# A change to a kernel

A Trainium2 kernel in raw Bass. Each change is traced through the code before it is run; then its result is given, and at the end why.

## The inputs

From the reference program:

~~~python
D_MODEL = 1024
BATCH = 1
SEQ = 256
DEPTH = 2
GRID_W = 64
CTX_LEN = 256
HEAD_DIM = 64
N_SLOTS = D_MODEL // HEAD_DIM
CONV_CH = D_MODEL // 2
CONV_W = 3
NA_HEADS = N_SLOTS // 2
NA_ROWS = 8
NA_COLS = 16
SWA_HEADS = N_SLOTS // 2
SWA_KV_HEADS = max(1, SWA_HEADS // 4)
SWA_WINDOW = 128
BLOCK = 128
DIFF_HEADS = N_SLOTS // 4
D_FF = 256 * math.ceil(8 * D_MODEL / 3 / 256)
N_EXPERTS = 8
TOP_K = 2
D_FF_EXPERT = D_FF // 2
ROPE_THETA = 10000.0
EPS = 1e-6
NEG = -1e30
N_EVEN = (DEPTH + 1) // 2
N_ODD = DEPTH // 2
NA_W = NA_HEADS * HEAD_DIM
EV_Q = 3 * CONV_CH + NA_W
EV_KV = 2 * NA_W
EV_OUT = CONV_CH + NA_W
C_Q = SWA_HEADS * HEAD_DIM
C_KV = SWA_KV_HEADS * HEAD_DIM
D_QK = DIFF_HEADS * 2 * HEAD_DIM
D_V = DIFF_HEADS * 2 * HEAD_DIM
OD_Q = C_Q + D_QK
OD_KV = 2 * C_KV + D_QK + D_V
OD_OUT = C_Q + D_V
NORM_EPS = 1e-6
D_FF_2 = 2816
CONV_CH_2 = 1024
CONV_WIDTH = 31
SSM_D_INNER = 1024
SSM_HEAD_DIM = 64
SSM_HEADS = SSM_D_INNER // SSM_HEAD_DIM
SSM_GROUPS = 2
def setup_inputs(seed=0):
    out = dict(first_inputs(seed))
    for name, value in second_inputs(seed + 1).items():
        if name != "x":
            out[name + "_2"] = value
    return out
def setup_inputs(seed=0):
    import zlib
    import numpy as np
    out = dict(_drawn_inputs(seed))
    spreads = {}
    factors = {'ev_q_g': 8.0,
     'ev_k_g': 8.0,
     'ev_rpb': 8.0,
     'od_cq_g': 8.0,
     'od_ck_g': 8.0,
     'od_sink': 8.0,
     'od_dq_g': 6.592,
     'od_dk_g': 3.808,
     'od_lam_q1': 2.892,
     'od_lam_k2': 4.086,
     'od_subln_g': 3.364,
     'conv_dw_b_2': 2.708,
     'conv_ln_b_2': 5.211,
     'ssm_conv_b_2': 3.173}
    for name, (base, spread) in spreads.items():
        noise = np.random.default_rng([zlib.crc32(name.encode()), seed]).standard_normal(out[name].shape)
        drawn = base * np.exp(spread * noise) if base else spread * noise
        out[name] = jnp.asarray(drawn.astype(out[name].dtype))
    for name, factor in factors.items():
        out[name] = (out[name] * factor).astype(out[name].dtype)
    return out
~~~

## The kernel

This version passes the check below. Parts that the changes do not touch are left out, as marked.

~~~python
from contextlib import ExitStack
import concourse.bass as bass
from concourse import mybir
import numpy as np
F32 = mybir.dt.float32
F32R = mybir.dt.float32r
ACT = mybir.ActivationFunctionType
ALU = mybir.AluOpType
AX = mybir.AxisListType
P = 128
TOK = 256
NT = TOK // P
D = 1024
KD = D // P
N = 512
HD = 64
# ... lines 17 to 21 left out
EXPERTS = 8
# ... lines 23 to 29 left out
        self.turn = None
        self.per = 0
    def at(self, ahead=0):
# ... lines 33 to 51 left out
        self.eng, self.sem, self.plan, self.key, self.n = eng, sem, plan, key, 0
    def put(self, ins, name=None):
        ins.then_inc(self.sem, 1)
        self.n += 1
        for each in name if isinstance(name, tuple) else (name,):
            if each:
                self.plan["new"][each] = (self.key, self.n)
        return ins
    def link(self, ins, name=None):
        self.put(ins, name)
        self.eng.wait_ge(self.sem, self.n)
def constants():
    i = np.arange(P)
    ident = np.eye(P)
    upto = (i[:, None] <= i[None, :]) * 1.0
    after = (i[:, None] > i[None, :]) * 1.0
# ... lines 68 to 73 left out
    before = np.broadcast_to((e[None, :] < e[:, None]).reshape(1, -1) * 1.0, (P, EXPERTS * EXPERTS))
    iota = np.broadcast_to(np.arange(TOK + 1) * 1.0, (P, TOK + 1))
    base = np.concatenate([ident, upto, after, lat, ctx, before, pick, iota], 1)
    tok = np.arange(TOK).reshape(NT, P).T
    key = np.arange(TOK)
    col, kcol = tok % 64, key % 64
    c0 = np.clip(col - 8, 0, 64 - 16)
    near = np.where((kcol >= c0[..., None]) & (kcol < c0[..., None] + 16), 0.0, -1e30)
    band = np.where(np.abs(key - tok[..., None]) <= 128, 0.0, -1e30)
# ... lines 83 to 97 left out
def program(nc, a, out, plan):
# ... lines 99 to 102 left out
    def sem(name):
        if name not in sems:
            sems[name] = ctx.enter_context(nc.semaphore(name))
        return sems[name]
    def sb(name, shape, dt=F32):
        return ctx.enter_context(nc.sbuf_tensor(name, shape, dt))
    h = sb("h", [P, NT, D])
    hc = sb("hc", [P, NT, D])
# ... lines 111 to 122 left out
    ident, upto, after = kb[:, 0:P], kb[:, P:2 * P], kb[:, 2 * P:3 * P]
    pick_lat, pick_ctx = kb[:, 3 * P:4 * P], kb[:, 4 * P:5 * P]
    before = kb[:, 5 * P:5 * P + 64]
# ... lines 126 to 133 left out
    negm = sb("negm", [P, 64])
    den = sb("den", [P, 64])
    mhalf = sb("mhalf", [P, 96])
    few = sb("few", [P, 16])
    seed, epsc, onec, sublng, lame = few[:, 0:2], few[:, 2:3], few[:, 3:4], few[:, 4:5], few[:, 5:9]
# ... lines 139 to 153 left out
        for name, (shape, dt) in parts.items():
# ... lines 155 to 161 left out
    R_E = region("e", p=([P, 2, NT, 6 * N], F32), qT=([P, 4, 2 * TOK], F32), kT=([P, 4, 2 * TOK], F32),
# ... lines 163 to 175 left out
    R_M = region("m", hhi=([P, FT, TOK], F32R), hlo=([P, FT, TOK], F32R), xmhi=([P, NT, D], F32R),
# ... lines 177 to 185 left out
    psum = [ctx.enter_context(nc.psum_tensor(f"bank{i}", [P, N], F32)) for i in range(8)]
    G, U, O, T = psum[0:2], psum[2:4], psum[4:6], psum[6:8]
# ... lines 188 to 212 left out
    class Load:
        def __init__(self, eng):
            self.eng, self.r = eng, Count()
        def unit(self, src, kt, n):
# ... lines 217 to 220 left out
            self.eng.dma_start(to, src).then_inc(sem(f"raw_in{slot}"), 16)
            self.r.n += 1
        def after(self, name):
            if not plan["dry"]:
                key, n = old[name]
                self.eng.wait_ge(sem(f"{key}_done"), n)
# ... lines 227 to 292 left out
        def tile_by_tile(self, xh, xl, k0, kt, n, banks, start, stop, mark=False):
# ... lines 294 to 399 left out
        for at, src in enumerate(units):
# ... lines 401 to 416 left out
    class FfnPe(Ffn):
        def turn_over(self, n):
            self.eng.wait_ge(sem("product_ready"), self.pairs.at(0))
            self.eng.wait_ge(sem("turned_lo"), self.pairs.at(-1))
            for f in range(n // P):
                for t in range(NT):
                    c = (f % 2) * TOK + t * P
                    ins = nc.tensor.transpose(T[f // 2][:, c:c + P], hs[:, t, f * P:f * P + P], ident)
            ins.then_inc(sem("turned"), 1)
        def pair(self, n, former, also=None, later=None):
# ... lines 427 to 440 left out
        def down(self, f, by_tile=False, also=None):
            ws = widths(f)
            last_tile = (len(ws) - 1) * 4
            for c, banks in enumerate((O, U)):
# ... lines 445 to 448 left out
                for n, (k0, kt) in enumerate(down_spans(f, c)):
                    if c == 0:
                        self.eng.wait_ge(sem("turned_lo"), self.pairs.at(0 if k0 + kt > last_tile else -1))
# ... lines 452 to 474 left out
        def pair(self, n, former, tile, roots=None):
# ... lines 476 to 512 left out
        def pair(self, n, former, tile, later=None, roots=None):
# ... lines 514 to 580 left out
        def after(self, *names):
            for name in names:
                if plan["dry"]:
                    continue
                key, n = old[name]
                self.eng.wait_ge(sem(f"{key}_done"), n)
# ... lines 587 to 613 left out
    def project_act(e, s, k, cols_, to, extra=None, post=None, order=None, scale=None, roots=None):
# ... lines 615 to 617 left out
            def take():
                if post:
                    post(c // N, banks)
                    e.eng.sem_inc(sem("out_done"), 1)
                    return
                if roots and i == 0:
                    roots()
                for t in range(NT):
                    ins = nc.scalar.activation(to(t, c, n), banks[t][:, 0:n], ACT.Copy,
                                               scale=scale(t) if scale else 1.0)
                ins.then_inc(sem("out_done"), 1)
# ... lines 629 to 667 left out
    xf = y[:, :, :].rearrange("p t d -> p (t d)").rearrange("p (k c) -> p k c", k=KD)
# ... lines 669 to 702 left out
    def norm_dve(e, src, tag, to=None, between=None):
# ... lines 704 to 731 left out
        pair = next(i for i in (2, 0, 1) if i not in taken and i != first)
# ... lines 733 to 735 left out
        def turn(t, half):
            e.after(f"{of}:h{t}{half}")
            for k in range(4):
                ins = nc.tensor.transpose(banks[t][half][:, k * P:k * P + P],
                                          h[:, t, (4 * half + k) * P:(4 * half + k) * P + P], ident)
            e.put(ins, f"{tag}:xT{t}{half}")
# ... lines 742 to 824 left out
        for n, (row, to) in enumerate(vec_sums(p)):
# ... lines 826 to 833 left out
        p, row = (st, 3 + st)[group // 2], group % 2
# ... lines 835 to 841 left out
        at = 0
# ... lines 843 to 853 left out
        former = None
# ... lines 855 to 860 left out
        f.down(FF, also=lambda c, n: inside_ffn_pe(e, f, (FF1, IN_O0)[st], c, n))
    def dense_mod_act(e, f, st):
        former = None
# ... lines 864 to 868 left out
        former = None
# ... lines 870 to 927 left out
    def side_load(e, dst, src, name):
        e.eng.dma_start(dst, src).then_inc(sem("in_" + name), 16)
# ... lines 930 to 938 left out
        for tile, row, src in prm_src:
# ... lines 940 to 971 left out
    def late(l, st, chunk_, turn_=None):
# ... lines 973 to 991 left out
        bank = (G, U, O)[e.outs.n % 3][0]
# ... lines 993 to 1026 left out
    def mod_chunk_act(e, s, c):
        bank = (G, U, O)[e.outs.n % 3][0]
        part, c0 = c // 2, c * N % D
        to = {0: mr[0:4, c0:c0 + N], 1: mr[0:4, D + c0:D + c0 + N], 2: gates[0:4, 0, c0:c0 + N],
              3: late_rows[0:4, c0:c0 + N], 4: late_rows[0:4, D + c0:D + c0 + N],
              5: gates[0:4, 1, c0:c0 + N]}[part]
        def take():
            nc.scalar.activation(to, bank[0:4, :], ACT.Copy).then_inc(sem("out_done"), 1)
# ... lines 1035 to 1045 left out
    def first_norm_act(e, half):
# ... lines 1047 to 1049 left out
        for k in range(4 * half, 4 * half + 4):
            e.after(f"in_e0:xT{k // 2}")
            bank = banks[k // 2][:, (k % 2) * TOK:(k % 2) * TOK + TOK]
# ... lines 1053 to 1057 left out
    def mod_columns_dve(e, i, gain, cols_, name, bank=None):
# ... lines 1059 to 1061 left out
        for st in range(2):
# ... lines 1063 to 1082 left out
        for st in range(2):
# ... lines 1084 to 1091 left out
    class Early:
# ... lines 1093 to 1095 left out
        def squares_act(self, e, t):
            e.put(nc.scalar.activation(self.rows(t), self.of[:, t, :], ACT.Square, scale=D ** -0.5,
                                       accum_out=row_root(t)), f"{self.tag}:ss{t}")
# ... lines 1099 to 1105 left out
        def out_act(self, e, r):
            e.after(f"{self.tag}:xT{r}")
            for k in range(4):
                kk = 4 * r + k
                e.put(nc.scalar.activation(self.turned[:, kk, :], self.banks[k // 2][:, k % 2 * TOK:k % 2 * TOK + TOK],
                                           ACT.Identity, bias=self.shift(kk), scale=self.scale(kk)),
# ... lines 1112 to 1120 left out
    def cut_x(e, name, pairs, dep):
        for b in pairs:
            e.after(dep(b))
            cut_pair(e, name, b)
    prob = [tmp[:, i, 0:N] for i in range(2)]
# ... lines 1126 to 1161 stand in the diff
                e.after(f"merged{i}")
# ... lines 1163 to 1245 stand in the diff
        return col_ap.rearrange("p (h o) -> p h o", o=1).broadcast_to([P, heads, width])
# ... lines 1247 to 1253 left out
    def even_items(st):
        items = []
        for hd in range(NA_H):
            for t in range(NT):
                keys = slice(0, 2 * TOK) if st == 0 else slice(TOK, 2 * TOK)
# ... lines 1259 to 1261 left out
                items.append(dict(
                    n=2 * TOK if st == 0 else TOK, q=even_query(st, hd)[:, t * P:t * P + P], k=kT[:, hd // 2, keys],
                    adds=[(ident, R_E["bias"][:, hd % 2, t, :])] if st == 0 else [], v=vs,
# ... lines 1265 to 1278 left out
    def even_pool(e):
# ... lines 1280 to 1284 left out
        for hd in range(NA_H):
            if hd >= 2:
                e.eng.wait_ge(sem("scores"), 2 * (hd - 1))
# ... lines 1288 to 1424 left out
    def conv_tile_dve(e, st, b, to=None, gate=None):
        to = xf if to is None else to
# ... lines 1427 to 1444 left out
    def heads_out_dve(e, tag, n_items, base, head_at):
        e.eng.wait_ge(sem("out_ready"), base + n_items)
        e.eng.wait_ge(sem("exp_done"), base + n_items)
# ... lines 1448 to 1467 left out
    pl, pc, sq, gain, qTo, kTo, band, rope, unit_, gcos, gsin, gcol = (
        R_O[n] for n in ("pl", "pc", "sq", "gain", "qT", "kT", "band", "rope", "one", "gcos", "gsin", "gcol"))
    lamv, sink, nsink, sinke, router, vtop = small.values()
# ... lines 1471 to 1482 left out
    def odd_out_act(e, s):
        for c, banks in enumerate((G, U)):
            def take():
                for t in range(NT):
                    ins = nc.scalar.activation(y[:, t, c * N:c * N + N], banks[t][:, :], ACT.Copy)
                ins.then_inc(sem("out_done"), 1)
            s.step(take)
        e.outs.n += 2
    def window_items():
        items = []
        for hd in range(8):
            for t in range(NT):
                half = slice((hd % 2) * HD, (hd % 2) * HD + HD)
                kv = hd // 4
# ... lines 1497 to 1502 stand in the diff
        items = []
        for hd in range(4):
            v = [pl[:, t_, 1792 + hd * P:1792 + hd * P + P] for t_ in range(NT)] + \
                [pc[:, t_, 768 + hd * P:768 + hd * P + P] for t_ in range(NT)]
# ... lines 1507 to 1529 stand in the diff
        side_load(e, kTo[:, 0, :], a["k_band"], "odd")
        side_load(e, rope[:, :, :, :].rearrange("p a t d -> p (a t d)"), a["k_rope"], "odd")
        for g, name in enumerate(("od_cq_g", "od_dq_g", "od_ck_g", "od_dk_g")):
            side_load(e, gain[:, g, :], a[name].broadcast_to([P, HD]), "odd")
# ... lines 1534 to 1536 left out
        for i, name in enumerate(("od_lam_q1", "od_lam_k1", "od_lam_q2", "od_lam_k2")):
            side_load(e, lamv[:, i * HD:i * HD + HD], a[name].broadcast_to([P, HD]), "odd")
        side_load(e, sink[:, :], a["od_sink"].broadcast_to([P, 8]), "odd")
# ... lines 1540 to 1555 left out
    by_head = lambda ap: ap.rearrange("p (h d) -> p h d", d=HD)
# ... lines 1557 to 1562 left out
        for hd, n, g in parts:
# ... lines 1564 to 1594 left out
        at = hd % 16 * HD
# ... lines 1596 to 1633 left out
    def odd_k_act(e, i, outs):
# ... lines 1635 to 1643 left out
        if i == 2:
            e.after("ss_l")
            e.put(nc.scalar.activation(ss[:, SS_L:SS_L + 24], ss[:, SS_L:SS_L + 24], ACT.Sqrt, scale=1.0 / HD,
                                       bias=epsc[:, 0:1]), "std_l")
# ... lines 1648 to 1658 left out
        if i == 3:
            e.after("ss_c")
            e.put(nc.scalar.activation(ss[:, SS_C:SS_C + 24], ss[:, SS_C:SS_C + 24], ACT.Sqrt, scale=1.0 / HD,
                                       bias=epsc[:, 0:1]), "std_c")
# ... lines 1663 to 1736 left out
    def odd_k_out(e):
        e.after("dlT_ps")
        for b in range(2):
            e.put(nc.scalar.activation(kTo[:, 2 + 2 * b:4 + 2 * b, 0:TOK], halves(T[b][:, :]), ACT.Copy), "dlT")
        e.after("lam dots")
        e.link(nc.scalar.activation(lame[:, 2:4], lame[:, 0:2], ACT.Exp), "lam exp")
    def odd_k_take(e):
        _, diffs = key_banks(e.outs.n - 1)
        e.after("dkT_ps")
        for b in range(2):
            e.put(nc.vector.tensor_scalar(kTo[:, 2 + 2 * b:4 + 2 * b, TOK:2 * TOK], halves(diffs[b][:, :]), gcol[:, 1:2],
                                          None, ALU.mult), "dkT")
    def lambda_dve(e):
        for i in range(2):
            pr = lamv[:, 2 * i * HD:2 * i * HD + HD]
# ... lines 1752 to 1829 stand in the diff
        own, at = diff_other[half][:, t * 2 * P:t * 2 * P + 2 * P], 4 * half + 2 * t
        e.link(nc.vector.tensor_tensor(own, diff_head(half, t), diff_head(half, t), ALU.mult))
        e.link(nc.vector.tensor_reduce(ss[:, at:at + 2], two_heads(own), AX.X, ALU.add), f"subln{half}:ss")
    def diff_finish_dve(e, half):
        e.after(f"subln{half}:root")
        for t in range(NT):
            own, at = two_heads(diff_head(half, t)), 4 * half + 2 * t
# ... lines 1837 to 1843 stand in the diff
            diff_squares_dve(e, 1, t)
        s.step()
        diff_finish_dve(e, 1)
        cut_x(e, "cat_o", (2,), lambda b: f"att_d:oT{b}")
        s.step()
        cut_x(e, "cat_o", (3,), lambda b: f"att_d:oT{b}")
    def diff_turn_pe(e, half):
        e.after(f"att_d:o{half}")
        for k in range(2):
            for t in range(NT):
                c = k * TOK + t * P
                ins = nc.tensor.transpose(psum[4 + half][:, c:c + P], diff_head(half, t)[:, k * P:k * P + P], ident)
# ... lines 1856 to 1860 left out
    mhi, mlo, xmhi, xmlo, ohi, olo, sel, selT, mask, kept, turn, order, slot_of, weight, share, ids = R_M.values()
# ... lines 1862 to 1871 left out
        for i, shape in enumerate(EXPERT_SHAPES):
# ... lines 1873 to 1891 left out
        at = lambda i: O[0][:, 64 + 8 * i:72 + 8 * i]
# ... lines 1893 to 2014 left out
    def experts_pe(e, f):
        s = f.s
        def turn_over(i, n):
            w = wide(i)
            e.eng.wait_ge(sem("product_ready"), f.pairs.at(0))
            e.eng.wait_ge(sem("turned_lo"), f.pairs.at(-1))
            for q in range(n // P):
                for t in range(w):
                    c = q * w * P + t * P
                    ins = nc.tensor.transpose(T[c // N][:, c % N:c % N + P], hs[:, t, q * P:q * P + P], ident)
            ins.then_inc(sem("turned"), 1)
        follow(e, s, "moe_c")
        for i in range(EXPERTS):
# ... lines 2028 to 2049 left out
            for c, banks in enumerate((O, U)):
# ... lines 2051 to 2053 left out
                for u, (k0, kt) in enumerate(EXPERT_SPANS):
                    if c == 0:
                        e.eng.wait_ge(sem("turned_lo"), f.pairs.at(0 if k0 + kt > last_tile else -1))
# ... lines 2057 to 2223 left out
        e.link(nc.vector.scalar_tensor_tensor(out=h[:, t, part], in0=y[:, t, part], scalar=ss[:, t:t + 1],
                                              in1=h[:, t, part], op0=ALU.mult, op1=ALU.add),
               (f"{tag}:h{t}{half}", tag + ":h"))
# ... lines 2227 to 2229 left out
        row = gates[:, i % 2, :]
# ... lines 2231 to 2271 left out
        k, at = (PE_TILES[1], i) if i < 8 else (PE_TILES[0], i - 10)
# ... lines 2273 to 2391 left out
        for half in range(2):
# ... lines 2393 to 2424 left out
        for half in range(2):
# ... lines 2426 to 2463 left out
        e.link(nc.scalar.activation(ABS, ABS, ACT.Exp, scale=-1.0))
        e.link(nc.scalar.activation(ABS, ABS, ACT.Ln, bias=onec[:, 0:1]))
# ... lines 2466 to 2525 left out
        def take():
            post(0, first)
            e.eng.sem_inc(sem("out_done"), 1)
# ... lines 2529 to 2608 left out
        e.link(nc.vector.scalar_tensor_tensor(out=DT.rearrange("p t h -> p (t h)"), in0=DT.rearrange("p t h -> p (t h)"),
                                              scalar=0.0, in1=ABS.rearrange("p t h -> p (t h)"),
                                              op0=ALU.max, op1=ALU.add))
# ... lines 2612 to 2717 left out
    def dilated_items():
        items = []
        for t in range(NT):
            for g in range(3):
                for hd in range(8):
                    n = (t + 1) * P
                    b = g * 4 + hd // 2
                    items.append(dict(
                        n=n, q=dilated_query(b, hd % 2)[:, t * P:t * P + P], k=kTa[:, b, 0:n],
                        adds=[(slope[:, hd, :], dist[:, t, 0:n]), (one[:, :], dil[:, g, t, 0:n])],
                        v=[p_a[:, t_, 3072 + g * N + hd // 2 * P:3072 + g * N + hd // 2 * P + P]
                           for t_ in range(t + 1)],
                        o=psum[4 + 2 * ((t * 3 + g) % 2) + hd % 2][:, hd // 2 * P:hd // 2 * P + P]))
        return items
# ... lines 2732 to 2777 left out
    def dil_every(e, base):
        def every(i):
            if i >= 9 and (i - 9) % 8 == 0:
                raw_take((i - 9) // 8)
            for at, part in ((27, merge_low_dve), (30, merge_share_dve)):
                if i == at:
                    part(e, base, 0)
            if i in (31, 32, 34):
                merge_scale_dve(e, 0, (31, 32, 34).index(i))
            if i in (35, 36):
                merge_add_dve(e, 0, i - 34, raw_out(0))
            if i == A_TURN + 4:
                dil_cut_dve(e, 0)
        def raw_take(gi):
            e.eng.wait_ge(sem("out_ready"), TURNED4 + 8 * gi + 8)
# ... lines 2793 to 2797 left out
    def merge_low_dve(e, base, t):
        e.eng.wait_ge(sem("exp_done"), base + 24 * (t + 1))
        e.eng.wait_ge(sem("max_done"), base + 24 * (t + 1))
# ... lines 2801 to 2818 left out
    def merge_add_dve(e, t, g, to):
        former = raw_out(t * 3) if g == 1 else to
# ... lines 2821 to 2901 left out
    def inside_ffn_dve(e, s, x, i):
        st = int(x is IN_O0)
        if i in VEC_STEPS:
            vector_dve(e, st, VEC_STEPS.index(i))
# ... lines 2906 to 2910 left out
    def inside_ffn_pe(e, f, x, c, n):
        if c == 0 and n in (2, 4):
            if n == 2:
                e.eng.wait_ge(sem("silu_done"), f.pairs.at(0))
# ... lines 2915 to 2921 stand in the diff
    def on(n):
        return STAGES >= n
    with ctx:
# ... lines 2925 to 3013 left out
        def _(act):
# ... lines 3015 to 3046 left out
            if on(3):
                act.sem_inc(sem("out_done"), 2)
                e.outs.n += 2
                for st, (dst, n) in enumerate(((pl, OW), (pc, OW - OQ))):
                    s.with_(lambda i, outs=e.outs.n: (odd_q_act, odd_k_act)[st](e, i, outs))
# ... lines 3052 to 3058 stand in the diff
                    diff_turn_act(e, half)
# ... lines 3060 to 3093 left out
        def _(dve):
# ... lines 3095 to 3113 left out
            for st, src in enumerate((h, hc)):
                def every(i):
                    if st and i == 0:
                        resid_scale_dve(e, "res_e0", first_out, 1)
                    if st and i in (1, 2):
                        resid_add_dve(e, h, "res_e0", i - 1)
                    if st and i in LATE_LO:
                        s.late(LATE_LO.index(i) % 2)
                    if i in (4, 6):
                        cut_pair(e, f"cat_e{st}", (i - 4) // 2, conv1_out if st else None)
                    if i in (8, 10):
                        if st:
# ... lines 3126 to 3132 stand in the diff
                s.until = None if st else s.r.n + 2
                s.with_(lambda i: ff0_dve(e, s, i, first_out) if st else context_conv_dve(e, i, first_out))
                project_dve(e, s, D, D)
                s.with_(None)
                if st:
                    resid_half_dve(e, src, f"res_e{st}", first_out, 0)
                    resid_half_dve(e, src, f"res_e{st}", first_out, 1)
            if on(2):
                for st, src in enumerate((h, hc)):
# ... lines 3142 to 3144 left out
                    resid_dve(e, src, f"res_f{st}")
            if on(3):
                e.outs.n += 2
                for st, n in enumerate((OW, OW - OQ)):
                    s.with_(lambda i, outs=e.outs.n: odd_k_dve(e, i, outs) if st else odd_q_dve(e, s, i, outs))
# ... lines 3150 to 3156 stand in the diff
                    s.step()
                e.outs.n += 2
                resid_dve(e, h, "res_o", e.outs.n)
            if on(4):
                moe_norm_dve(e)
                cut_x(e, "moe_c", range(4), lambda b: f"moe:xf{2 * b + 1}")
# ... lines 3163 to 3178 left out
            if on(6):
                for i, (tag, l, g_, of, posted) in enumerate((("a1", 0, 4, "rh", "proj"), ("b0", 1, 0, "ra1", "ffn"))):
                    raw_dve(e, s, tag, of, lambda k: gain_b2(l, g_)[:, k:k + 1], posted)
                    dense(f, post_dve(e, "r" + tag, 2 + i), roots(tag))
# ... lines 3183 to 3189 stand in the diff
                rat = post_dve(e, "rat", 4)
# ... lines 3191 to 3196 left out
        def _(pe):
# ... lines 3198 to 3203 left out
            for st in range(2):
# ... lines 3205 to 3208 left out
                def also(i):
                    if st == 0 and i == 4:
                        e.after("in_e1:xe1")
                    chunks(i)
                    if st:
                        even_ctx_pe(e, i)
                    elif i in (1, 2):
                        IN_E1.turn_pe(e, i - 1)
# ... lines 3217 to 3235 left out
            if on(3):
                e.outs.n += 2
                e.after("in_o0:xe1")
                for st, n in enumerate((OW, OW - OQ)):
                    follow(e, s, f"in_o{st}")
                    def also(i):
                        if st:
                            odd_q_pe(e, i)
                            if i == 1:
                                s.needs[6] = lambda: odd_twins_pe(e)
                        elif i == 0:
                            pe.wait_ge(sem("y_done"), f.ys.n)
                        elif i in (2, 3):
# ... lines 3249 to 3255 stand in the diff
                loaded(e, "gates1")
# ... lines 3257 to 3272 left out
            if on(6):
# ... lines 3274 to 3279 left out
                attn_pe(e, ATT0[4], A_ITEMS, lambda e, i: e.after(f"raw{i // 8 - 2}") if i % 8 == 0 and i >= 16
                        else None, "dilqk2", "dilqk5", "masks", "qa last zeros",
                        turn=lambda e, i: dil_before_turn_pe(e, i), aside=lambda e, i: dil_aside_pe(e, i),
                        tb=TURNED4)
# ... lines 3284 to 3311 left out
~~~

## The check

Each version is built for the chip and then run in the instruction-level simulator with its race detector on. The run must end, and the outputs must be finite and agree with the reference within bounds. A version can fail by a data race, a semaphore race, a deadlock, NaN or inf, wrong values, a read of memory that it has not written, or a refusal by the build. The simulator fills memory that was never written with NaN and refuses most reads of bytes that still belong to an earlier tile. The race detector takes semaphore waits and drains, with what follows from them, as order. Queue order serves between TensorE's matmuls and transposes, except in the row-tile case below; on another engine it does not order a compute instruction's write after an earlier compute instruction's read, whatever the distance. It also counts as data races, when nothing orders them, two engines on one PSUM bank and 32-partition quadrant, reads included; two matmuls from different row tiles of one tiling mode into one bank and quadrant; and two Pool instructions in which different Q7 cores both read or both write the same 16 partitions, the cores being counted from each operand's start partition. A wait on an engine's compute instruction covers its earlier compute instructions. Most reads of SBUF or PSUM bytes last written under another tensor's name are refused, padding included.

## Change 1, to the kernel above

~~~diff
--- before.py
+++ after.py
@@ -1126,36 +1126,92 @@
     probT = [tmp[:, i, N:2 * N] for i in range(2)]
     SC, PT = psum[0:2], psum[2:4]
     ITEM = Count()
-    def turned_items(items):
-        return {i: u for u, i in enumerate(i for i, it in enumerate(items) if not it.get("lead"))}
+    def scores_of(it, i):
+        bank, n, adds = SC[i % 2], it["n"], it["adds"]
+        ins = nc.tensor.matmul(bank[:, 0:n], it["q"], it["k"], start=True, stop=not adds)
+        for j, (l_, r_) in enumerate(adds):
+            ins = nc.tensor.matmul(bank[:, 0:r_.shape[-1]], l_, r_, start=False, stop=j == len(adds) - 1)
+        return ins
+    def product_of(it, u):
+        kt = it["n"] // P
+        for k in range(kt):
+            ins = nc.tensor.matmul(it["o"], probT[u % 2][:, k * P:k * P + P], it["v"][k], start=k == 0, stop=k == kt - 1)
+        return ins
+    def turned_over(it, u, row):
+        for k in range(it["n"] // P):
+            ins = nc.tensor.transpose(PT[u % 2][:, k * P:k * P + P], row[:, k * P:k * P + P], ident)
+        return ins
     def attn_pe(e, base, items, ready, *deps, turn=None, aside=None, tb=None):
         e.after(*deps)
         last = len(items)
         tb = base if tb is None else tb
-        place = turned_items(items)
         def scores(i):
-            it = items[i]
             if ready:
                 ready(e, i)
             if i >= 2:
                 e.eng.wait_ge(sem("exp_done"), base + i - 1)
-            bank = SC[i % 2]
-            n = it["n"]
-            adds = it["adds"]
-            nc_last = nc.tensor.matmul(bank[:, 0:n], it["q"], it["k"], start=True, stop=not adds)
-            for j, (l_, r_) in enumerate(adds):
-                nc_last = nc.tensor.matmul(bank[:, 0:r_.shape[-1]], l_, r_, start=False, stop=j == len(adds) - 1)
-            nc_last.then_inc(sem("scores"), 1)
+            scores_of(items[i], i).then_inc(sem("scores"), 1)
         def outputs(i):
-            it, u = items[i], place[i]
-            e.eng.wait_ge(sem("probT_done"), tb + u + 1)
-            if it.get("o_free"):
-                it["o_free"](e)
-            kt = it["n"] // P
-            for k in range(kt):
-                ins = nc.tensor.matmul(it["o"], probT[u % 2][:, k * P:k * P + P], it["v"][k],
-                                       start=k == 0, stop=k == kt - 1)
-            ins.then_inc(sem("out_ready"), 1)
+            e.eng.wait_ge(sem("probT_done"), tb + i + 1)
+            if items[i].get("o_free"):
+                items[i]["o_free"](e)
+            product_of(items[i], i).then_inc(sem("out_ready"), 1)
+        scores(0)
+        for i in range(last):
+            if i + 1 < last:
+                scores(i + 1)
+            e.eng.wait_ge(sem("exp_done"), base + i + 1)
+            if i >= 2:
+                e.eng.wait_ge(sem("probT_done"), tb + i - 1)
+            if turn:
+                turn(e, i)
+            turned_over(items[i], i, prob[i % 2]).then_inc(sem("prob_turned"), 1)
+            if i >= 1:
+                outputs(i - 1)
+            if aside:
+                aside(e, i)
+        outputs(last - 1)
+    def attn_dve(e, base, items, every=None, tb=None):
+        tb = base if tb is None else tb
+        def take(i):
+            e.eng.wait_ge(sem("prob_turned"), tb + i + 1)
+            if i >= 2:
+                e.eng.wait_ge(sem("out_ready"), tb + i - 1)
+            n = items[i]["n"]
+            nc.vector.tensor_copy(probT[i % 2][:, 0:n], PT[i % 2][:, 0:n]).then_inc(sem("probT_done"), 1)
+        for i, it in enumerate(items):
+            e.eng.wait_ge(sem("scores"), base + i + 1)
+            nc.vector.tensor_reduce(negm[:, i:i + 1], SC[i % 2][:, 0:it["n"]], AX.X, ALU.max, negate=True)\
+                .then_inc(sem("max_done"), 1)
+            if i >= 1:
+                take(i - 1)
+            if every:
+                every(i)
+        take(len(items) - 1)
+    def attn_act(e, base, items, also=None, tb=None):
+        tb = base if tb is None else tb
+        for i, it in enumerate(items):
+            if also:
+                also(i)
+            e.eng.wait_ge(sem("max_done"), base + i + 1)
+            if i >= 2:
+                e.eng.wait_ge(sem("prob_turned"), tb + i - 1)
+            nc.scalar.activation(prob[i % 2][:, 0:it["n"]], SC[i % 2][:, 0:it["n"]], ACT.Exp,
+                                 bias=negm[:, i:i + 1], accum_out=den[:, i:i + 1]).then_inc(sem("exp_done"), 1)
+    def odd_attn_pe(e, base, items, *deps):
+        e.after(*deps)
+        last, place = len(items), odd_places(items)
+        def scores(i):
+            if i == FIRST_PAIR:
+                e.after("dlT", "dkT")
+            if i >= 2:
+                e.eng.wait_ge(sem("exp_done"), base + i - 1)
+            scores_of(items[i], i).then_inc(sem("scores"), 1)
+        def outputs(i):
+            e.eng.wait_ge(sem("probT_done"), base + place[i] + 1)
+            if items[i].get("o_free"):
+                e.after(items[i]["o_free"])
+            product_of(items[i], place[i]).then_inc(sem("out_ready"), 1)
         def turn_over(i):
             u = place[i]
             if items[i].get("pair"):
@@ -1163,83 +1219,59 @@
             else:
                 e.eng.wait_ge(sem("exp_done"), base + i + 1)
             if u >= 2:
-                e.eng.wait_ge(sem("probT_done"), tb + u - 1)
-            if turn:
-                turn(e, i)
-            for k in range(items[i]["n"] // P):
-                ins = nc.tensor.transpose(PT[u % 2][:, k * P:k * P + P], prob[i % 2][:, k * P:k * P + P], ident)
-            ins.then_inc(sem("prob_turned"), 1)
+                e.eng.wait_ge(sem("probT_done"), base + u - 1)
+            turned_over(items[i], u, rows4[i % 4]).then_inc(sem("prob_turned"), 1)
         scores(0)
+        scores(1)
         waiting = None
         for i in range(last):
-            if i + 1 < last:
-                scores(i + 1)
-            now = i
-            if items[i].get("lead"):
-                now = i - 1 if i and items[i - 1].get("pair") else None
-            elif items[i].get("pair"):
-                now = "later"
-            if now != "later":
-                if now is not None:
-                    turn_over(now)
+            if i + 2 < last:
+                scores(i + 2)
+            if i in place:
+                turn_over(i)
                 if waiting is not None:
                     outputs(waiting)
-                waiting = now
-            if aside:
-                aside(e, i)
-        if items[last - 1].get("pair"):
-            turn_over(last - 1)
-            if waiting is not None:
-                outputs(waiting)
-            waiting = last - 1
+                waiting = i
+            odd_aside_pe(e, i)
         outputs(waiting)
-    def attn_dve(e, base, items, floor, *deps, every=None, tb=None):
-        e.after(*deps)
-        tb = base if tb is None else tb
-        place = turned_items(items)
+    def odd_attn_dve(e, base, items):
+        for i, it in enumerate(items):
+            if i >= 1 and items[i - 1].get("pair"):
+                diff_merge_dve(e, base, items, i - 1)
+            e.eng.wait_ge(sem("scores"), base + i + 1)
+            col = negm[:, it["col"]:it["col"] + 1]
+            if "floor" in it:
+                e.link(nc.vector.tensor_reduce(col, SC[i % 2][:, :], AX.X, ALU.max, negate=True))
+                nc.vector.tensor_tensor(col, col, it["floor"], ALU.min).then_inc(sem("max_done"), 1)
+            else:
+                nc.vector.tensor_reduce(col, SC[i % 2][:, :], AX.X, ALU.max, negate=True).then_inc(sem("max_done"), 1)
+            odd_every_dve(e, base, items, i)
+        diff_merge_dve(e, base, items, len(items) - 1)
+    def odd_attn_act(e, base, items):
+        place = odd_places(items)
         def take(i):
             u = place[i]
-            e.eng.wait_ge(sem("prob_turned"), tb + u + 1)
+            e.eng.wait_ge(sem("prob_turned"), base + u + 1)
             if u >= 2:
-                e.eng.wait_ge(sem("out_ready"), tb + u - 1)
-            n = items[i]["n"]
-            nc.vector.tensor_copy(probT[u % 2][:, 0:n], PT[u % 2][:, 0:n]).then_inc(sem("probT_done"), 1)
+                e.eng.wait_ge(sem("out_ready"), base + u - 1)
+            nc.scalar.activation(probT[u % 2], PT[u % 2][:, :], ACT.Copy).then_inc(sem("probT_done"), 1)
         for i, it in enumerate(items):
-            e.eng.wait_ge(sem("scores"), base + i + 1)
-            col = negm[:, i:i + 1]
-            if floor and floor(i) is not None:
-                e.link(nc.vector.tensor_reduce(col, SC[i % 2][:, 0:it["n"]], AX.X, ALU.max, negate=True))
-                nc.vector.tensor_tensor(col, col, floor(i), ALU.min).then_inc(sem("max_done"), 1)
-            else:
-                nc.vector.tensor_reduce(col, SC[i % 2][:, 0:it["n"]], AX.X, ALU.max, negate=True)\
-                    .then_inc(sem("max_done"), 1)
-            if i >= 1:
-                former = items[i - 1]
-                if former.get("pair"):
-                    former["merge"](e, i - 1)
-                elif not former.get("lead"):
-                    take(i - 1)
-                elif i >= 2 and items[i - 2].get("pair"):
-                    take(i - 2)
-            if every:
-                every(i)
-        if items[-1].get("pair"):
-            items[-1]["merge"](e, len(items) - 1)
+            odd_also_act(e, i)
+            if i - 2 in place and "pair" not in it:
+                take(i - 2)
+            e.eng.wait_ge(sem("max_done"), base + i + 1)
+            held = i - 4
+            if held >= 0:
+                if held in place:
+                    e.eng.wait_ge(sem("prob_turned"), base + place[held] + 1)
+                else:
+                    e.after(f"merged{held + 1}")
+            c = it["col"]
+            nc.scalar.activation(rows4[i % 4], SC[i % 2][:, :], ACT.Exp, bias=negm[:, c:c + 1], accum_out=den[:, c:c + 1])\
+                .then_inc(sem("exp_done"), 1)
+            if i - 2 in place and "pair" in it:
+                take(i - 2)
         take(len(items) - 1)
-    def attn_act(e, base, items, also=None, tb=None):
-        tb = base if tb is None else tb
-        place = turned_items(items)
-        for i, it in enumerate(items):
-            if also:
-                also(i)
-            e.eng.wait_ge(sem("max_done"), base + i + 1)
-            if i >= 2:
-                if items[i - 2].get("lead"):
-                    e.after(f"merged{i - 1}")
-                else:
-                    e.eng.wait_ge(sem("prob_turned"), tb + place[i - 2] + 1)
-            nc.scalar.activation(prob[i % 2][:, 0:it["n"]], SC[i % 2][:, 0:it["n"]], ACT.Exp,
-                                 bias=negm[:, i:i + 1], accum_out=den[:, i:i + 1]).then_inc(sem("exp_done"), 1)
     def paired(ap, half):
         return ap.rearrange("p (j s d) -> p j s d", s=2, d=HD)[:, :, half, :]
     def over(col_ap, heads, width):
@@ -1497,6 +1529,7 @@
                 v = [pl[:, t_, 1152:1152 + P] for t_ in range(NT)] + [pc[:, t_, 128:128 + P] for t_ in range(NT)]
                 at = hd % 4 * P
                 items.append(dict(n=2 * TOK, q=qTo[half, hd // 2, t * P:t * P + P], k=kTo[half, kv, :],
+                                  col=2 * hd + t, floor=nsink[:, hd:hd + 1],
                                   adds=[(unit_[:, :], band[:, t, :])], v=v, o=psum[4 + 2 * kv + t][:, at:at + P]))
         return items
     def diff_items():
@@ -1507,23 +1540,29 @@
             for t in range(NT):
                 for i in range(2):
                     half = slice(i * HD, i * HD + HD)
-                    it = dict(n=2 * TOK, q=qTo[half, 4 + hd, t * P:t * P + P], k=kTo[half, 2 + hd, :], adds=[])
-                    if i == 0:
-                        it["lead"] = True
-                    else:
-                        it.update(pair=True, v=v, merge=diff_merge_dve,
+                    it = dict(n=2 * TOK, q=qTo[half, 4 + hd, t * P:t * P + P], k=kTo[half, 2 + hd, :], adds=[],
+                              col=16 + 4 * hd + 2 * t + i)
+                    if i == 1:
+                        it.update(pair=True, v=v,
                                   o=psum[4 + hd // 2][:, (2 * t + hd % 2) * P:(2 * t + hd % 2) * P + P])
                     items.append(it)
-        items[1]["o_free"] = lambda e: e.after("att_w:o")
+        items[1]["o_free"], items[9]["o_free"] = "att_w:o0", "att_w:oT0"
         return items
-    def diff_merge_dve(e, i):
-        e.eng.wait_ge(sem("exp_done"), ATT0[2] + i + 1)
-        c = vtop[:, (i - W_END) // 2:(i - W_END) // 2 + 1]
-        e.link(nc.vector.reciprocal(c, den[:, i:i + 1]))
-        e.link(nc.vector.scalar_tensor_tensor(out=c, in0=c, scalar=lame[:, 0:1], in1=den[:, i - 1:i],
+    FIRST_PAIR, W_LAST, W_TURNS, D_HALF = 10, (7, 19), (12, 25), 23
+    def odd_items():
+        w, d = window_items(), diff_items()
+        return w[0:10] + d[0:2] + w[10:13] + d[2:4] + w[13:16] + d[4:16]
+    def odd_places(items):
+        return {i: u for u, i in enumerate(i for i, it in enumerate(items) if "o" in it)}
+    def diff_merge_dve(e, base, items, i):
+        e.eng.wait_ge(sem("exp_done"), base + i + 1)
+        n = items[i]["col"]
+        c = vtop[:, (n - 16) // 2:(n - 16) // 2 + 1]
+        e.link(nc.vector.reciprocal(c, den[:, n:n + 1]))
+        e.link(nc.vector.scalar_tensor_tensor(out=c, in0=c, scalar=lame[:, 0:1], in1=den[:, n - 1:n],
                                               op0=ALU.mult, op1=ALU.mult))
-        own, other = prob[(i - 1) % 2], prob[i % 2]
-        e.put(nc.vector.scalar_tensor_tensor(out=other[:, :], in0=other[:, :], scalar=c, in1=own[:, :],
+        own, other = rows4[(i - 1) % 4], rows4[i % 4]
+        e.put(nc.vector.scalar_tensor_tensor(out=other, in0=other, scalar=c, in1=own,
                                              op0=ALU.mult, op1=ALU.add), f"merged{i}")
     def odd_pool(e):
         e.after("in_o0:x")
@@ -1752,78 +1791,72 @@
             e.link(nc.vector.tensor_tensor(pr, pr, lamv[:, (2 * i + 1) * HD:(2 * i + 2) * HD], ALU.mult))
             e.link(nc.vector.tensor_reduce(lame[:, i:i + 1], pr, AX.X, ALU.add), "lam dots")
         e.link(nc.vector.tensor_scalar(sublng[:, :], cols[:, 1, 104:105], 1.0 - LAM_INIT, None, ALU.mult), "sublng")
-    W_END, W_TURNS, D_HALF = 16, (20, 22), 24
-    def odd_floor(i):
-        return nsink[:, i // NT:i // NT + 1] if i < W_END else None
-    def window_sinks_dve(e, base):
-        e.eng.wait_ge(sem("exp_done"), base + W_END)
-        e.eng.wait_ge(sem("max_done"), base + W_END)
-        two = lambda ap: ap.rearrange("p (h t) -> p h t", t=NT)
-        e.link(nc.vector.tensor_tensor(two(sinke[:, :]), two(negm[:, 0:16]), over(sink[:, :], 8, NT), ALU.add),
-               "sink args")
-    def window_sinks_act(e):
-        e.after("sink args")
-        e.link(nc.scalar.activation(sinke[:, :], sinke[:, :], ACT.Exp), "sink exps")
-    def window_out_dve(e, base):
-        e.after("sink exps")
-        e.link(nc.vector.tensor_tensor(den[:, 0:16], den[:, 0:16], sinke[:, :], ALU.add))
-        e.link(nc.vector.reciprocal(den[:, 0:16], den[:, 0:16]))
-        e.eng.wait_ge(sem("out_ready"), base + W_END)
-        for t in range(NT):
-            for half in range(2):
-                at = slice(4 * half, 4 * half + 4)
-                r = den[:, 0:16].rearrange("p (h t) -> p h t", t=NT)[:, at, t:t + 1]
-                e.link(nc.vector.tensor_tensor(by_head(hc[:, t, 0:N])[:, at, :], paired(psum[4 + 2 * half + t][:, :], half),
-                                               r.broadcast_to([P, 4, HD]), ALU.mult), "att_w:o")
-    def odd_ready(e, i):
-        if i == W_END:
-            e.after("dlT", "dkT")
+    eight = lambda half: slice(8 * half, 8 * half + 8)
+    two = lambda ap: ap.rearrange("p (h t) -> p h t", t=NT)
+    def window_sinks_dve(e, base, half):
+        e.eng.wait_ge(sem("max_done"), base + W_LAST[half] + 1)
+        e.link(nc.vector.tensor_tensor(two(sinke[:, eight(half)]), two(negm[:, eight(half)]),
+                                       over(sink[:, 4 * half:4 * half + 4], 4, NT), ALU.add), f"sink args{half}")
+    def window_sinks_act(e, half):
+        e.after(f"sink args{half}")
+        e.link(nc.scalar.activation(sinke[:, eight(half)], sinke[:, eight(half)], ACT.Exp), f"sink exps{half}")
+    def window_out_dve(e, base, items, half):
+        own = den[:, eight(half)]
+        e.after(f"sink exps{half}")
+        e.eng.wait_ge(sem("exp_done"), base + W_LAST[half] + 1)
+        e.link(nc.vector.tensor_tensor(own, own, sinke[:, eight(half)], ALU.add))
+        e.link(nc.vector.reciprocal(own, own))
+        e.eng.wait_ge(sem("out_ready"), base + odd_places(items)[W_LAST[half]] + 1)
+        for t in range(NT):
+            e.link(nc.vector.tensor_tensor(by_head(hc[:, t, 0:N])[:, 4 * half:4 * half + 4, :],
+                                           paired(psum[4 + 2 * half + t][:, :], half),
+                                           two(own)[:, :, t:t + 1].broadcast_to([P, 4, HD]), ALU.mult), f"att_w:o{half}")
     def odd_aside_pe(e, i):
         if i in W_TURNS:
             b = W_TURNS.index(i)
-            e.after("att_w:o")
+            e.after(f"att_w:o{b}")
             for k in range(2):
                 for t in range(NT):
                     at, c = (2 * b + k) * P, k * TOK + t * P
-                    ins = nc.tensor.transpose(psum[6 + b][:, c:c + P], hc[:, t, at:at + P], ident)
+                    ins = nc.tensor.transpose(psum[5 + b][:, c:c + P], hc[:, t, at:at + P], ident)
             e.put(ins, f"att_w:oT_ps{b}")
     def odd_also_act(e, i):
-        if i == W_END + 1:
-            window_sinks_act(e)
-        if i - 2 in W_TURNS:
-            b = W_TURNS.index(i - 2)
+        if i in (10, 22):
+            window_sinks_act(e, i // 22)
+        if i - 3 in W_TURNS:
+            b = W_TURNS.index(i - 3)
             e.after(f"att_w:oT_ps{b}")
-            e.put(nc.scalar.activation(xf[:, 2 * b:2 * b + 2, :].rearrange("p k t -> p (k t)"), psum[6 + b][:, :], ACT.Copy),
+            e.put(nc.scalar.activation(xf[:, 2 * b:2 * b + 2, :].rearrange("p k t -> p (k t)"), psum[5 + b][:, :], ACT.Copy),
                   f"att_w:oT{b}")
-    def odd_every_dve(e, base):
-        def every(i):
-            if i == W_END:
-                window_sinks_dve(e, base)
-                lambda_total_dve(e)
-            if i == W_END + 1:
-                window_out_dve(e, base)
-            if i in (25, 27):
-                cut_x(e, "cat_o", (i // 27,), lambda b: f"att_w:oT{b}")
-            if i in (28, 29):
-                if i == 28:
-                    diff_shares_dve(e, base, 0)
-                diff_scale_dve(e, 0, i - 28)
-            if i in (30, 31):
-                diff_squares_dve(e, 0, i - 30)
-        return every
+    def odd_every_dve(e, base, items, i):
+        if i == 8:
+            lambda_total_dve(e)
+        if i in (9, 20):
+            window_sinks_dve(e, base, i // 20)
+        if i in (11, 24):
+            window_out_dve(e, base, items, i // 24)
+        if i in (17, 29):
+            cut_x(e, "cat_o", (i // 29,), lambda b: f"att_w:oT{b}")
+        if i == 27:
+            diff_shares_dve(e, base, items, 0)
+        if i in (27, 28):
+            diff_scale_dve(e, 0, i - 27)
+        if i in (30, 31):
+            diff_squares_dve(e, 0, i - 30)
     def lambda_total_dve(e):
         e.after("lam exp")
         e.link(nc.vector.tensor_tensor(lame[:, 0:1], lame[:, 2:3], lame[:, 3:4], ALU.subtract))
         e.link(nc.vector.tensor_scalar(lame[:, 0:1], lame[:, 0:1], -1.0, -LAM_INIT, ALU.mult, ALU.add))
     diff_other = (y[:, 1, 0:N], tmp[:, 0, 0:N])
+    rows4 = prob + [sq[:, t, 0:N] for t in range(NT)]
     diff_head = lambda half, t: hc[:, t, N + 2 * P * half:N + 2 * P * half + 2 * P]
     two_heads = lambda ap: ap.rearrange("p (h d) -> p h d", d=P)
-    def diff_shares_dve(e, base, half):
-        e.eng.wait_ge(sem("out_ready"), base + W_END + 4 * half + 4)
-        own = den[:, W_END + 8 * half:W_END + 8 * half + 8]
+    def diff_shares_dve(e, base, items, half):
+        e.eng.wait_ge(sem("out_ready"), base + odd_places(items)[(D_HALF, len(items) - 1)[half]] + 1)
+        own = den[:, 16 + 8 * half:24 + 8 * half]
         e.link(nc.vector.reciprocal(own, own))
     def diff_scale_dve(e, half, t):
-        r = den[:, W_END + 8 * half:W_END + 8 * half + 8].rearrange("p (h t i) -> p h t i", t=NT, i=2)
+        r = den[:, 16 + 8 * half:24 + 8 * half].rearrange("p (h t i) -> p h t i", t=NT, i=2)
         e.link(nc.vector.tensor_tensor(two_heads(diff_head(half, t)), two_heads(psum[4 + half][:, t * 2 * P:t * 2 * P + 2 * P]),
                                        r[:, :, t, 0:1].broadcast_to([P, 2, P]), ALU.mult))
     def diff_squares_dve(e, half, t):
@@ -1837,7 +1870,7 @@
             e.link(nc.vector.tensor_tensor(own, own, over(ss[:, at:at + 2], 2, P), ALU.mult), f"att_d:o{half}")
     def diff_out_dve(e, s, base):
         diff_finish_dve(e, 0)
-        diff_shares_dve(e, base, 1)
+        diff_shares_dve(e, base, O_ITEMS, 1)
         for t in range(NT):
             diff_scale_dve(e, 1, t)
         for t in range(NT):
@@ -2915,7 +2948,7 @@
             x.turn_pe(e, n // 4)
     E_ITEMS = [even_items(0), free_gates(even_items(1))]
     LATE_HI, LATE_LO = (1, 2, 3, 5), (5, 7, 9, 11)
-    W_ITEMS, D_ITEMS, A_ITEMS = window_items(), diff_items(), dilated_items()
+    O_ITEMS, A_ITEMS = odd_items(), dilated_items()
     ATT0 = [0, 16, 32, 48, 64]
     TURNED4 = 56
     STAGES = plan["stop"]
@@ -3052,7 +3085,7 @@
                     project_act(e, s, D, n, lambda t, c, w: dst[:, t, c:c + w], order=OD_ORDER[st])
                 s.with_(None)
                 odd_k_out(e)
-                attn_act(e, ATT0[2], W_ITEMS + D_ITEMS, lambda i: odd_also_act(e, i))
+                odd_attn_act(e, ATT0[2], O_ITEMS)
                 expert_shapes(s, 4)
                 for half in range(2):
                     s.step()
@@ -3126,7 +3159,7 @@
                             FF0.scaled_dve(e, (i - 8) // 2)
                         else:
                             context_gated_dve(e, (i - 8) // 2)
-                attn_dve(e, ATT0[st], E_ITEMS[st], None, every=every)
+                attn_dve(e, ATT0[st], E_ITEMS[st], every=every)
                 heads_out_dve(e, f"att_e{st}", 16, ATT0[st], lambda half: slice(half, 7 + half, 2))
                 cut_x(e, f"cat_e{st}", range(2, 4), lambda b: f"att_e{st}:oT{b}")
                 first_out = e.outs.n
@@ -3150,7 +3183,7 @@
                     project_dve(e, s, D, n, order=OD_ORDER[st])
                 s.with_(None)
                 odd_k_take(e)
-                attn_dve(e, ATT0[2], W_ITEMS + D_ITEMS, odd_floor, every=odd_every_dve(e, ATT0[2]))
+                odd_attn_dve(e, ATT0[2], O_ITEMS)
                 expert_shapes(s, 4)
                 diff_out_dve(e, s, ATT0[2])
                 for _ in range(2):
@@ -3183,7 +3216,7 @@
                 raw_dve(e, s, "in_at", "rb0", lambda k: gain_b2(1, 2)[:, k:k + 1], "ffn")
                 project_dve(e, s, D, QKV)
                 every, raw_take = dil_every(e, ATT0[4])
-                attn_dve(e, ATT0[4], A_ITEMS, None, every=every, tb=TURNED4)
+                attn_dve(e, ATT0[4], A_ITEMS, every=every, tb=TURNED4)
                 raw_take(5)
                 merge_dve(e, ATT0[4])
                 dil_cut_dve(e, 1)
@@ -3249,7 +3282,7 @@
                             IN_O1.turn_pe(e, i - 2)
                     project_pe(e, s, [(xhi, xlo, KD)], n, f"in_o{st}", also, OD_ORDER[st])
                 odd_k_pe(e)
-                attn_pe(e, ATT0[2], W_ITEMS + D_ITEMS, odd_ready, "ckT", "qoT1", "band", aside=odd_aside_pe)
+                odd_attn_pe(e, ATT0[2], O_ITEMS, "ckT", "qoT1", "band")
                 follow(e, s, "cat_o")
                 odd_out_pe(e, s, 0)
                 odd_out_pe(e, s, 4)
~~~

### Trace

1. Hunks in order.
 - Attention core: `scores_of`, `product_of`, `turned_over` are factored out; `attn_pe/dve/act` keep only the plain case. New `odd_attn_pe/dve/act` use SC banks 0,1, PT banks 2,3, `probT`, four rows `rows4`, and semaphores `scores`, `max_done`, `exp_done`, `prob_turned`, `probT_done`, `out_ready`. The PT copy moves from Vector to Scalar.
 - Items: `col` and `floor` fields, string `o_free`, interleaving in `odd_items`, merge by `col`.
 - Window/diff helpers: sinks and outputs by half, turns into `psum[5+b]`, a new schedule, `rows4 = prob + sq` rows.
 - Call sites: `O_ITEMS`, dropped `floor` arguments.

2. Plain attention. Old `place[i]` was i for items without `lead`; new lines use i. `prob_turned >= tb+i-1` equals old `tb+place[i-2]+1`. PE order stays scores(i+1), turn, outputs(i-1), aside. Calls pass `every=` by keyword. Nothing changes for E_ITEMS or A_ITEMS.

3. Positions: w0..9 at 0..9, d0,d1 at 10,11, w10..12 at 12..14, d2,d3 at 15,16, w13..15 at 17..19, d4..15 at 20..31. Places: 0..9 as is, 11→10, 12..14→11..13, 16→14, 17..19→15..17, then 21,23,25,27,29,31→18..23. There are 32 scores/exps and 24 turns; 32+24=56=`TURNED4`, and 32+32=64=`ATT0[4]`. `W_LAST=(7,19)` are w7 and w15; `D_HALF=23` is d7. Constants fit.

4. Does Scalar skip or misorder a `take`? `i-2 in place` fires at most once per i, before or after the exp by `"pair" in it`; it covers placed items up to 29, and `take(len(items) - 1)` covers 31. Item 30 is unplaced. The takes follow place order.

5. Deadlock, first trips. PE issues scores 0,1; loop 0 does scores(2) after exp 0, then turn(0). Scalar trip 2 does take(0) after `prob_turned` 33, then exp 2. PE loop 1: scores(3) after exp 1, turn(1), outputs(0) after `probT_done` 33. The take needs turn(0) only, so it closes.

6. Trips 9 to 16. Vector trip 9 makes sink args0, waiting `max_done` 40 of its own. Scalar trip 10 makes exps0. Vector trip 11 waits `exp_done` 40 and `out_ready` 40; product 7 is issued at PE loop 8. PE loop 11 turns item 11 after merged11, which starts Vector trip 12 and needs only exp 11. PE loop 12: turn(12), outputs(11) waits att_w:o0 (Vector 11) and take(11), which Scalar does in trip 13 before exp 13. Scores(14), earlier in loop 12, needs exp 12, and Scalar trip 12 has no take, since 10 is unplaced. Aside 12 follows. Scalar trip 15 waits `att_w:oT_ps0` only then. Trip 14 holds row 2 for merged11, already done. Trip 16 is a pair: exp 16, then take(14). PE loop 16 needs merged16 at Vector trip 17's start, before that trip's `cut_x`. No cycle.

7. Trips 20 to 31. Sink args1 at Vector 20 waits `max_done` 52; exps1 at Scalar 22; Vector 24 waits `out_ready` 50 = place 17+1, product 19 issued in PE loop 21 after take(19) in Scalar 21. Scalar 23: exp 23, take(21). PE loop 25: scores(27) after exp 25, turn(25) after merged25, outputs(23) after take(23) in Scalar 25, aside after att_w:o1. Scalar 28 waits that aside; Vector 29 waits Scalar 28. Vector 27 waits `out_ready` 52, product 23 from PE loop 25. End: Vector's last merge31 frees turn(31), Scalar's final take frees `outputs(31)`. It terminates.

8. Are rows reused too early? Exp i overwrites row i-4. A placed row waits its `prob_turned`; an unplaced lead waits `merged{held+1}`. Item 14 on row 2: lead 10 was read by merged11. Item 24 on row 0: lead 20, merged21. A pair's in-place write finishes before its turn, because `turn_over` waits merged{i}. Closed for both cases.

9. `probT` and PT. Take u waits product u-2 via `out_ready >= base+u-1`; turn u waits take u-2. Scalar may now write `probT`, formerly Vector's bytes: take(0) comes after Scalar has waited Vector's `max_done` of items 0 and 1, which covers Vector's earlier work. Later Vector writers reach it through `out_ready`, which PE posts after waiting Scalar's `probT_done`.

10. Can two engines' increments meet one `probT_done` wait? Vector's even increments reached 32, and PE consumed all in the even outputs before posting any odd `prob_turned`; Scalar then runs 33..56. PE's final output waits 56 before A_ITEMS. Ordered.

11. Banks 4 to 7. Window heads 0–3 write 4,5; heads 4–7 write 6,7; diff heads write 4 then 5. Vector reads 4,5 at trip 11 while items 8,9 go to 6,7; d1's write to bank 4 waits att_w:o0. Turns b=0 write bank 5 after att_w:o0; Scalar reads at 15; d9 (item 25, first in bank 5) waits `att_w:oT0`. Turns b=1 use bank 6 after att_w:o1. Vector reads bank 4 at 27,28 after the last bank-4 product, place 19. The name att_w:o{half} ends on t=1, so it covers both tiles. The Trainium skill says a collision is per bank and quadrant, and no unordered pair is left.

12. SC reuse: scores(i+2) waits exp i, and exp i waits max i, so neither reader overlaps. Scores use 64-row halves in turn, possible row-tile pairs: same-bank items i and i+2 are separated by that same wait. Each product group closes before the next starts in a bank, so `start` clears nothing that is still accumulating.

13. Statistics. `col` is 2hd+t for windows and 16+4hd+2t+i for diffs, matching the old layout. `nsink[:, hd:hd+1]` equals the old i//NT. `sinke`, `negm`, `den` halves are disjoint columns; Vector reads `den` 0..7 after `exp_done` 40, 8..15 after 52. `diff_shares_dve` inverts 16..23 after merges that are linked. `two(own)[:, :, t:t+1]` is [128,4,1], broadcast to 64.

14. Early uses. `lambda_total_dve` at trip 8 waits "lam exp", posted in `odd_k_out` before Scalar's attention, and precedes the first merge at 12. Scores(10) waits dlT and dkT, both posted before the attention loops. Cutting pair 0 at trip 17 comes after scores 17, which covers the earlier projection reads on PE.

15. `sq` as rows 2,3. Is it free? Its shape and other users are left out. Exp 2 writes it after `max_done` of item 2, so after Vector's `odd_k_take` and after Scalar's own `odd_k_out`; q and k preparation ends before these. Whole 512-column rows are written before any read under the same name. Copies PSUM→SBUF on Scalar are legal, the merge has both SBUF inputs starting at partition 0, and 512 fp32 fill one bank.

16. Weighing: no printed line gives a fault; waits, indices and banks agree. The riskiest new access is the exp into the `sq` rows; `held = i - 4` with its two waits closes reuse, and `max_done` closes earlier Vector use. The remainder is the unseen shape and Pool use of `sq`. The forecast is a pass.

Verdict before the run: it passes the check (chance of passing: 83 in 100).

### Result

The version passed the check. It also gave the right result on a Trainium2 chip.

## Why change 1 passed

A near version failed with a semaphore race:

~~~text
SemaphoreRace: DVE (I-7703) increments semaphore 144:probT_done from 43 to 44 and is not ordered after PE (I-15331)'s wait for it >= 43, which can be met by Activation (I-3259) (incremented it to 43) and also by this update: on hardware the wait may pass after either.
~~~

From that version to this one:

~~~diff
--- before.py
+++ after.py
@@ -1235,12 +1235,5 @@
             odd_aside_pe(e, i)
         outputs(waiting)
-    def odd_taken(e, base, items, i, copy):
-        u = odd_places(items)[i]
-        e.eng.wait_ge(sem("prob_turned"), base + u + 1)
-        if u >= 2:
-            e.eng.wait_ge(sem("out_ready"), base + u - 1)
-        copy(probT[u % 2], PT[u % 2][:, :]).then_inc(sem("probT_done"), 1)
     def odd_attn_dve(e, base, items):
-        copied = lambda out, src: nc.vector.tensor_copy(out, src)
         for i, it in enumerate(items):
             if i >= 1 and items[i - 1].get("pair"):
@@ -1253,13 +1246,18 @@
             else:
                 nc.vector.tensor_reduce(col, SC[i % 2][:, :], AX.X, ALU.max, negate=True).then_inc(sem("max_done"), 1)
-            if i >= 2 and "floor" in items[i - 2]:
-                odd_taken(e, base, items, i - 2, copied)
             odd_every_dve(e, base, items, i)
         diff_merge_dve(e, base, items, len(items) - 1)
     def odd_attn_act(e, base, items):
-        copied = lambda out, src: nc.scalar.activation(out, src, ACT.Copy)
         place = odd_places(items)
+        def take(i):
+            u = place[i]
+            e.eng.wait_ge(sem("prob_turned"), base + u + 1)
+            if u >= 2:
+                e.eng.wait_ge(sem("out_ready"), base + u - 1)
+            nc.scalar.activation(probT[u % 2], PT[u % 2][:, :], ACT.Copy).then_inc(sem("probT_done"), 1)
         for i, it in enumerate(items):
             odd_also_act(e, i)
+            if i - 2 in place and "pair" not in it:
+                take(i - 2)
             e.eng.wait_ge(sem("max_done"), base + i + 1)
             held = i - 4
@@ -1272,7 +1270,7 @@
             nc.scalar.activation(rows4[i % 4], SC[i % 2][:, :], ACT.Exp, bias=negm[:, c:c + 1], accum_out=den[:, c:c + 1])\
                 .then_inc(sem("exp_done"), 1)
-            if i >= 2 and items[i - 2].get("pair"):
-                odd_taken(e, base, items, i - 2, copied)
-        odd_taken(e, base, items, len(items) - 1, copied)
+            if i - 2 in place and "pair" in it:
+                take(i - 2)
+        take(len(items) - 1)
     def paired(ap, half):
         return ap.rearrange("p (j s d) -> p j s d", s=2, d=HD)[:, :, half, :]
~~~

The easiest place to break is the semaphore `probT_done`, because the copy out of `PT` moves to the Scalar engine while PE waits on bare counts. It holds because in the odd attention only `take` in `odd_attn_act` increments it. One engine runs those 24 increments in place order, from 33 to 56.

In the near version `odd_attn_dve` copied the window items and `odd_attn_act` copied the pairs, both incrementing `probT_done`. With base 32, item 11 has place 10 and its Activation copy makes 43. Item 12 has place 11 and its DVE copy makes 44.

That DVE copy's own waits were `prob_turned` 44 and `out_ready` 42, after its trip's wait for `scores` 47; none of them needs Activation's copy, which follows exp 13. In PE loop 12 `turn_over(12)`, which waits for `probT_done` only up to 42, comes before `outputs(11)`, which waits for 43. So DVE's copy could arrive before Activation's. The message gives both increments; the PE wait is likely that of `outputs(11)`. PE could then multiply by a `probT` slot not yet filled.

The rule comes from the message: an increment that a wait did not count but that could also meet it must be ordered after the wait or after the increments that the wait counted. Between phases, PE's last waits, at 32 for the even items and 56 here, precede the other engine's next copies.

The trace in hindsight. Steps 4 and 10 decided the case: Scalar takes each of the 24 placed items once, in order, and each handover of `probT_done` is fenced by a PE wait, at 32 and at 56. Step 16 instead named the `sq` rows as the riskiest access; the near run shows that the shared semaphore count was at least as delicate. Step 15 rested on left-out lines for the shape of `sq` and for its earlier users. The pass settles that doubt for the simulator's check, and the chip run gave the right result too.

To carry over. When a change moves or splits copies that signal one counting semaphore, check that a single engine makes the increments throughout a phase, or that they are otherwise ordered one after another, and that at each handover the new engine's first increment is ordered after the old engine's last one or after the consumer's wait for that last count.
